# A change to a kernel

A Trainium2 kernel in raw Bass. Each change is traced through the code before it is run; then its result is given, and at the end why.

## The inputs

From the reference program:

~~~python
D_MODEL = 1024
BATCH = 1
SEQ = 512
DEPTH = 1
HEAD_DIM = 64
RWKV_WIDTH = D_MODEL // 2
RWKV_HEADS = RWKV_WIDTH // HEAD_DIM
DECAY_LORA = 64
ICLR_LORA = 64
RWKV_GN_EPS = 64e-5
NSA_WIDTH = D_MODEL // 4
NSA_HEADS = NSA_WIDTH // HEAD_DIM
N_BRANCH = 3
CMP_BLOCK = 32
CMP_STRIDE = 16
SEL_BLOCK = 64
SEL_TOPK = 16
WINDOW = 512
MEM_LEN = 256
MEM_WIDTH = D_MODEL // 4
MEM_HEADS = 4
MEM_HEAD_DIM = MEM_WIDTH // MEM_HEADS
MIX_WIDTH = RWKV_WIDTH + NSA_WIDTH + MEM_WIDTH
ROPE_THETA = 500000.0
ROPE_DIM = HEAD_DIM // 4
Q_BLOCK = 128
NORM_EPS = 1e-6
NEG_INF = -1e30
FORCE_SCORE = 1e4
RWKV_SIZES = (RWKV_WIDTH, RWKV_WIDTH, RWKV_WIDTH, RWKV_WIDTH, DECAY_LORA, ICLR_LORA)
NSA_SIZES = (NSA_WIDTH, NSA_WIDTH, NSA_HEADS * N_BRANCH) + (HEAD_DIM,) * 6
MEM_SIZES = (MEM_WIDTH, MEM_WIDTH)
RWKV_COLS = sum(RWKV_SIZES)
NSA_COLS = sum(NSA_SIZES)
MEM_COLS = sum(MEM_SIZES)
IN_COLS = RWKV_COLS + NSA_COLS + MEM_COLS
DEPTH_2 = 2
N_MIXERS = 2
N_HGRN_LAYERS = DEPTH_2 // 2
def setup_inputs(seed=0):
    out = dict(first_inputs(seed))
    for name, value in second_inputs(seed + 1).items():
        if name != "x":
            out[name + "_2"] = value
    return out
def setup_inputs(seed=0):
    import zlib
    import numpy as np
    out = dict(_drawn_inputs(seed))
    spreads = {}
    factors = {'rwkv_w_up': 8.0,
     'rwkv_k_k': 4.885,
     'rwkv_k_a': 3.099,
     'rwkv_ln_w': 4.143,
     'rwkv_ln_b': 8.0,
     'nsa_gate_b': 6.118,
     'nsa_out_g': 4.246,
     'mem_norm_g': 2.758,
     'mem_out_g': 4.009,
     'att_g_cq_2': 8.0,
     'att_w_iq_2': 3.383,
     'att_g_ik_2': 8.0,
     'att_b_ik_2': 8.0,
     'hgrn_lb_logits_2': 4.644,
     'hgrn_g_norm_2': 8.0}
    for name, (base, spread) in spreads.items():
        noise = np.random.default_rng([zlib.crc32(name.encode()), seed]).standard_normal(out[name].shape)
        drawn = base * np.exp(spread * noise) if base else spread * noise
        out[name] = jnp.asarray(drawn.astype(out[name].dtype))
    for name, factor in factors.items():
        out[name] = (out[name] * factor).astype(out[name].dtype)
    return out
~~~

## The kernel

This version passes the check below. Parts that the changes do not touch are left out, as marked.

~~~python
from contextlib import ExitStack
import numpy as np
import concourse.bass as bass
from concourse import mybir
F32 = mybir.dt.float32
F32R = mybir.dt.float32r
I32 = mybir.dt.int32
ALU = mybir.AluOpType
ACT = mybir.ActivationFunctionType
AX = mybir.AxisListType
P = 128
T = 512
QT = T // P
D = 1024
KT = D // P
HALVES = slice(0, 64), slice(64, P)
M = 256
HD = 64
# ... lines 19 to 22 left out
PR_R, PR_K, PR_V, PR_G, PR_WA = 0, 4, 8, 12, 16
PN_Q, PN_G, PN_C, PN_S, PN_W, PM_Q, PM_G = 17, 19, 21, 22, 23, 24, 26
# ... lines 25 to 32 left out
    at, plan = 0, {}
# ... lines 34 to 39 left out
PLAN, SLABS = stream_plan()
# ... lines 41 to 50 left out
class Ctx:
    def __init__(self, nc, ctx, aps):
        self.nc, self.ctx, self.a = nc, ctx, aps
        self.stage_sems = []
        self.bank = [ctx.enter_context(nc.psum_tensor(f"bank{i}", [P, T], F32)) for i in range(8)]
        self.ring = self.sb("ring", [P, RING, KT, P])
        self.slab_ready = [nc.alloc_semaphore(f"slab_ready{i}") for i in range(RING)]
        self.slab_cast = nc.alloc_semaphore("slab_cast")
        self.slab_split = nc.alloc_semaphore("slab_split")
        self.slab_done = nc.alloc_semaphore("slab_done")
    def sb(self, name, shape, dt=F32):
        return self.ctx.enter_context(self.nc.sbuf_tensor(name, shape, dt))
    def sem(self, name):
        self.stage_sems.append(self.nc.alloc_semaphore(name))
        return self.stage_sems[-1]
# ... lines 66 to 94 left out
    def cast_slab(self, act, n, i=0):
        act.wait_ge(self.slab_ready[n % RING], 16 * (n // RING + 1) + i * 16)
        if n >= self.held:
            act.wait_ge(self.slab_done, n - self.held + 1 + i * RING)
        act.activation(self.parts[:, self.place_of(n), 0, :, :], self.ring[:, n % RING, :, :], ACT.Copy).then_inc(self.slab_cast, 1)
    def split_slab(self, dve, n, i=0):
        dve.wait_ge(self.slab_cast, n + 1 + i * RING)
        dve.tensor_tensor(self.parts[:, self.place_of(n), 1, :, :], self.ring[:, n % RING, :, :],
                          self.parts[:, self.place_of(n), 0, :, :].bitcast(F32), ALU.subtract).then_inc(self.slab_split, 1)
# ... lines 104 to 118 left out
    for _ in range(n):
        pe.matmul(bank[:, 0:2 * P], con(c, "ident"), c.cst[:, 0:2, :], start=True, stop=True)
class TileParts:
    def __init__(self, c, tag, src, hi, lo):
        self.src, self.hi, self.lo = src, hi, lo
        self.cast, self.split = c.sem(f"{tag}_cast"), c.sem(f"{tag}_split")
    def scalar(self, act, k):
        act.activation(self.hi[:, k, :], self.src[:, k, :], ACT.Copy).then_inc(self.cast, 1)
    def vector(self, dve, k):
        dve.wait_ge(self.cast, k + 1)
        dve.tensor_tensor(self.lo[:, k, :], self.src[:, k, :], self.hi[:, k, :].bitcast(F32), ALU.subtract).then_inc(self.split, 1)
# ... lines 130 to 142 left out
def open_dense(c, parts, slab, act=None, dve=None):
# ... lines 144 to 154 left out
class Chain:
    def __init__(self, eng, sem):
        self.eng, self.sem, self.n = eng, sem, 0
    def link(self, ins):
        self.n += 1
        ins.then_inc(self.sem, 1)
        self.eng.wait_ge(self.sem, self.n)
def alloc(c):
# ... lines 163 to 165 left out
    c.cos = c.sb("cos", [P, T])
    c.sin = c.sb("sin", [P, T])
# ... lines 168 to 176 left out
    c.eps = c.sb("eps", [P, 4])
    shapes = dict(h=[P, KT, T], y=[P, KT, T], big=[P, HG_TILES, T], work=[P, 31 * T])
    with ExitStack() as plain:
        c.h, c.y, c.big, c.work = (plain.enter_context(c.nc.sbuf_tensor(n, s, F32)) for n, s in shapes.items())
# ... lines 181 to 183 left out
    c.maskf = c.big[:, 31, :]
    c.reset_in = c.nc.alloc_semaphore("reset_in")
def vec(c, name, m=0):
    j = VECS[name] + m
    return c.vecs[:, j:j + 1]
def con(c, name):
    return c.cst[:, CB[name], :]
def wk(c, at, *shape):
    n = int(np.prod(shape))
    v = c.work[:, at:at + n]
    if len(shape) == 1:
        return v
    names = "abcd"[:len(shape)]
    return v.rearrange(f"p ({' '.join(names)}) -> p {' '.join(names)}", **dict(zip(names[1:], shape[1:])))
# ... lines 198 to 203 left out
CH = 64
# ... lines 205 to 208 left out
def rwkv_rkv(c):
    return wk(c, 16 * T, 4, T)
def stage_in(c):
# ... lines 212 to 220 left out
    loaded, mem_loaded, consts, reset_in = c.sem("in_loaded"), c.sem("in_mem_loaded"), c.sem("in_consts"), c.sem("in_reset")
    squares, stats, roots, inverses = (c.sem(f"in_{n}") for n in ("squares", "stats", "roots", "inverses"))
    memh_ready, h_ready, mem_done, mem_out = (c.sem(f"in_{n}") for n in ("memh_ready", "h_ready", "mem_done", "mem_out"))
    gl_done, gl_out, scaled, omu_ready = (c.sem(f"in_{n}") for n in ("gl_done", "gl_out", "scaled", "omu_ready"))
    free = [c.sem(f"in_free{i}") for i in range(RING)]
    n_mem = PLAN["mem"]
    tables = 5
    ar, bk = rwkv_views(c)
    rkv = iclr = rwkv_rkv(c)
    n, excl, cum = (c.big[:, t:t + 4, :] for t in (17, 21, 25))
    tmp, inv = c.big[:, 29, :], c.big[:, 31, :]
    sig = [wk(c, (20 + m) * T, T) for m in range(3)] + [c.big[:, 30, :]]
    r, k, vv, wa = (c.big[:, t:t + 4, :] for t in (PR_R, PR_K, PR_V, PR_WA))
    sq_out, sums_made, root_out, inv_out, spread, n_out = (c.sem(f"rp_{x}") for x in
# ... lines 235 to 242 left out
    with nc.Block() as block:
# ... lines 244 to 337 left out
        def _(pe):
# ... lines 339 to 354 left out
            def key_spread(m):
# ... lines 356 to 359 left out
                pe.matmul(spread_banks[m % 2][:, :], con(c, "pick")[at, :], inv[at, :], start=True, stop=True,
                          tile_position=(32 * m, 0)).then_inc(spread, 1)
# ... lines 362 to 368 left out
            def bonus(m):
# ... lines 370 to 372 left out
                pe.matmul(rk_banks[m % 2][:, :], con(c, "blk"), iclr[:, m, :], start=True, stop=True).then_inc(rk_made, 1)
# ... lines 374 to 434 left out
        def _(dve):
            ch = Chain(dve, chain_s)
            dve.wait_ge(loaded, 16 * tables)
# ... lines 438 to 443 left out
            dve.wait_ge(norm.spread, 1)
# ... lines 445 to 448 left out
            def shift(i):
# ... lines 450 to 452 left out
                dve.wait_ge(scaled, i + 1)
                dve.scalar_tensor_tensor(c.big[:, t, 1:T], c.bank[i % RING][:, 0:T - 1], vec(c, "mu", t), c.big[:, t, 1:T],
                                         ALU.mult, ALU.add).then_inc(free[i % RING], 1)
            def key(m):
                dve.wait_ge(spread, m + 1)
# ... lines 458 to 475 left out
            def bonus_out(m):
                dve.wait_ge(rk_made, m + 1)
                dve.tensor_tensor(rkv[:, m, :], rk_banks[m % 2][:, :], vv[:, m, :], ALU.mult).then_inc(y_out, 1)
            for i in range(RW_HEAD):
                shift(i)
                if i == 2:
                    dve.wait_ge(roots, 1)
                    dve.reciprocal(root_m, root_m).then_inc(inverses, 1)
# ... lines 484 to 491 left out
                if i == 6:
                    dve.wait_ge(root_out, 1)
                    ch.link(dve.tensor_scalar(inv, inv, 1e-12, None, ALU.max))
                    dve.reciprocal(inv, inv).then_inc(inv_out, 1)
# ... lines 496 to 520 left out
def rwkv_levels():
    order = [(("ga", 0), ("gb", 0), ("ma", 0), ("mb", 0), ("vt", 0), ("bt", 0), ("et", 1), ("uy", 2)),
             (("p1", 0), ("x", 1), ("p1t", 0), ("xt", 1), ("sa", 2)),
             (("p2", 0), ("x2t", 1), ("p2t", 0), ("r2", 0), ("y", 2), ("st", 2)),
             (("p3t", 0), ("v1", 1), ("r3", 0), ("yt", 2)),
# ... lines 526 to 528 left out
        for names in order:
            levels.append([(n, s - lag) for n, lag in names if 0 <= s - lag < NCH and (n, s - lag) != ("st", NCH - 1)])
    return levels
DENSE_BANK = 5
# ... lines 533 to 538 stand in the diff
    flat = lambda x: x.rearrange("p a b -> p (a b)")
    gm = [flat(c.h[:, 2 * i:2 * i + 2, :]).rearrange("p (h t) -> p h t", h=8) for i in range(3)]
    w = c.h[:, 6, :]
    sv = [wk(c, 10240 + T * i, T) for i in range(3)]
    bt = [wk(c, 11776 + T * i, T) for i in range(3)]
    names = ("du", "dl", "ou", "r", "pa", "pat", "pb", "pbt", "et")
    buf = dict(zip(names, [c.big[:, i, :] for i in (*range(8), 28)]))
    u, ysb, st = (wk(c, 14336 + T * i, T) for i in range(3))
    yt = c.y[:, 0:4, :]
# ... lines 548 to 555 left out
    out_at, turn, before, held = {}, {}, {}, {}
    counts = {"dve": 0, "act": 0}
    for key in steps:
# ... lines 559 to 565 left out
        else:
            b = sum(1 for k2 in turn if k2[0] not in ("uy", "y")) % DENSE_BANK
            turn[key] = b
            before[key] = held.get(b)
# ... lines 570 to 576 stand in the diff
        e, n = out_at[key]
        eng.wait_ge(dve_out if e == "dve" else act_out, n)
    def need_made(eng, key):
        eng.wait_ge(made, made_at[key])
    def rows(ch):
        return HALVES[ch % 2]
    def heads(x, ch, h):
        return x[rows(ch), h * HD:(h + 1) * HD]
    def h8(x, ch):
        return x[rows(ch), :].rearrange("p (h t) -> p h t", h=8)
    def halves(key):
        return [bank(key)[HD * i:HD * i + HD, 0:4 * HD].rearrange("p (h t) -> p h t", h=4) for i in range(2)]
    def by_parity(x, at):
        v = x[at, :].rearrange("p (h t) -> p h t", h=8)
        return v[:, 0:8:2, :], v[:, 1:8:2, :]
# ... lines 592 to 598 stand in the diff
                for key in keys:
                    if before.get(key):
                        need(pe, *before[key])
# ... lines 602 to 634 left out
            def turned(ch):
                room(("vt", ch))
                for m in range(4):
                    at = (PR_V + m) * T + (ch - 1) * CH
                    src = c.big[:, :, :].rearrange("p a b -> p (a b)")[:, at:at + P]
# ... lines 640 to 794 left out
        def _(pool):
            mask = lambda n, at: con(c, n)[at, at].unsqueeze(1).to_broadcast([HD, 8, HD])
            b = buf
            for s in range(NCH + 2):
                if s < NCH:
# ... lines 800 to 810 left out
                    pool.tensor_tensor(h8(b["r"], s), h8(b["du"], s), mask("ident", rows(s)), ALU.add).then_inc(pool_in, 1)
# ... lines 812 to 817 left out
                        ins = pool.tensor_scalar(pcb[:, m * P:(m + 1) * P], con(c, "blk"), c.pc[:, m, s - 2:s - 1], None, ALU.mult)
                    ins.then_inc(pool_p, 1)
        @block.vector
        def _(dve):
# ... lines 822 to 831 left out
            for key in steps:
# ... lines 833 to 836 left out
                if name in ("ga", "gb"):
                    odd = name == "gb"
                    ins = dve.tensor_tensor(gm[ch % 3][:, odd:8:2, :], bank(key)[:, :].rearrange("p (h t) -> p h t", h=4),
                                            con(c, "gmask").unsqueeze(1).to_broadcast([P, 4, P]), ALU.mult)
                elif name in ("ma", "mb"):
                    odd = name == "mb"
# ... lines 843 to 859 left out
                elif name == "st":
# ... lines 861 to 863 left out
                    else:
                        need(dve, "st", ch - 1)
                        dve.tensor_tensor(st, bank(key)[:, :], st, ALU.add).then_inc(half, 1)
                        dve.wait_ge(half, ch)
# ... lines 868 to 871 left out
class Unit:
    def __init__(self, q, k, keys, mask, vals, keep=None):
        self.q, self.k, self.keys, self.mask, self.vals, self.keep = q, k, keys, mask, vals, keep
        self.parts = [(j * P, min(P, keys - j * P)) for j in range((keys + P - 1) // P)]
class Attend:
    SCORES, OUT = (0, 1, 2), (6, 7)
    WEIGHTS, TURNS = 5, 4
    TURN, SUM = 3, 4
    def __init__(self, c, tag, units, at, group, finishes, fill=None, turned=(3, 4, 5), aside=None, scale=HD ** -0.5):
        self.c, self.units, self.group, self.finishes, self.scale = c, units, group, finishes, scale
        self.fill, self.banks, self.aside = fill or {}, turned, aside
        sem = lambda n: c.sem(f"{tag}_{n}")
        self.scored, self.maxed, self.exped, self.kept = sem("scored"), sem("maxed"), sem("exped"), sem("kept")
        self.turned, self.copied = sem("turned"), sem("copied")
        self.summed, self.finished, self.chain = sem("summed"), sem("finished"), sem("chain")
        self.e = [wk(c, at + i * T, T) for i in range(self.WEIGHTS)]
        self.t = [wk(c, at + (self.WEIGHTS + i) * T, T) for i in range(self.TURNS)]
        n = len(units)
        self.low, self.den, self.inv = (wk(c, at + 9 * T, 3, 128)[:, i, 0:n] for i in range(3))
        self.kept_to = [sum(1 for u in units[:i + 1] if u.keep is not None) for i in range(n)]
        self.link = None
# ... lines 893 to 899 left out
    def tensor_turn(self, pe, n):
        c, units = self.c, self.units
# ... lines 902 to 931 left out
    def scalar_turn(self, act, n):
        units = self.units
# ... lines 934 to 947 left out
    def vector_turn(self, dve, n):
        units = self.units
        if self.link is None:
            self.link = Chain(dve, self.chain)
        ch = self.link
# ... lines 953 to 959 left out
        if 0 <= n - 1 < len(units) and units[n - 1].keep is not None:
            e = self.weights(n - 1)
            dve.wait_ge(self.exped, n)
            dve.tensor_tensor_reduce(e, e, units[n - 1].keep, 1.0, 0.0, ALU.mult, ALU.add, self.den[:, n - 1:n]).then_inc(self.kept, 1)
        if 0 <= n - self.SUM < len(units) and (n - self.SUM + 1) % self.group == 0:
            i, g = n - self.SUM, (n - self.SUM) // self.group
            self.wait_weights(dve, i)
            den, inv = (x[:, i + 1 - self.group:i + 1] for x in (self.den, self.inv))
            if units[i].keep is not None:
                ch.link(dve.tensor_scalar(den, den, 1e-30, None, ALU.max))
            ch.link(dve.reciprocal(inv, den))
            dve.wait_ge(self.summed, i + 1)
            pv = self.c.bank[self.OUT[g % 2]][:, 0:self.group * HD].rearrange("p (h d) -> p h d", d=HD)
            self.finishes[g](dve, ch, pv, inv).then_inc(self.finished, 1)
    def turns(self):
        return range(len(self.units) + self.SUM)
NC = (T - 32) // 16 + 1
def nsa_padded(c):
# ... lines 978 to 1113 stand in the diff
    y_out = c.sem("na_y_out")
    tmp = wk(c, 15616, 4, HD)
    units, finishes = [], []
    def spread(x):
        return x.unsqueeze(2).to_broadcast([P, 4, HD])
    def gated(q, b):
        def finish(dve, ch, pv, inv):
            g, dst = coef[:, (q * 3 + b) * 4:(q * 3 + b) * 4 + 4], out[:, q, 0:4, :]
            ch.link(dve.tensor_tensor(g, inv, c.gate[:, q, :].rearrange("p (h b) -> p h b", b=3)[:, :, b], ALU.mult))
            if b == 0:
                return dve.tensor_tensor(dst, pv, spread(g), ALU.mult)
# ... lines 1125 to 1127 left out
    def plain(q):
        def finish(dve, ch, pv, inv):
            return dve.tensor_tensor(out[:, q, 4:8, :], pv, spread(inv), ALU.mult)
        return finish
    for q in range(QT):
        cols, keys = slice(q * P, (q + 1) * P), (q + 1) * P
        causal = c.maskf[:, (QT - 1 - q) * P:T]
        sel, win = ((x[:, 0:keys], odd[:, i, 0:keys]) for i, x in enumerate((ks, kw)))
        units += [Unit(c.big[:, PN_Q + h // 2, cols], kc[:, h % 2, :], NC, cmask[:, 0, q, :], [vc[0:NC, :]], keep=cmask[:, 1, q, :])
                  for h in range(4)]
        units += [Unit(qr[:, h // 2, cols], sel[h % 2], keys, causal, [vs[:, j, :] for j in range(q + 1)]) for h in range(4)]
        units += [Unit(c.big[:, PM_Q + h // 2, cols], km[:, h % 2, h // 2, :], M, c.maskf[:, 0:M],
# ... lines 1140 to 1148 stand in the diff
        def _(sp):
            c.load_slabs(sp, PLAN["out"] + RING, PLAN["out"] + MIX_TILES)
        @block.tensor
        def _(pe):
            for n in at.turns():
                at.tensor_turn(pe, n)
            for q in range(QT):
                pe.wait_ge(o_sem, 4 + q)
                for m in range(4):
                    mm = pe.transpose(c.bank[q][:, m * P:(m + 1) * P],
                                      out[:, q, 2 * m:2 * m + 2, :].rearrange("p h d -> p (h d)"), con(c, "ident"))
# ... lines 1160 to 1176 stand in the diff
            dve.tensor_tensor(flat(sq), out, out, ALU.mult).then_inc(o_sem, 1)
            dve.wait_ge(o_sem, 1)
            dve.tensor_reduce(ssq, sq.rearrange("p q (h d) -> p (q h) d", d=HD), AX.X, ALU.add).then_inc(o_sem, 1)
            dve.wait_ge(root, 1)
            dve.reciprocal(ssq, ssq).then_inc(o_sem, 1)
            dve.wait_ge(o_sem, 3)
            for q in range(QT):
                dve.tensor_tensor(out[:, q, :, :], out[:, q, :, :], ssq[:, 8 * q:8 * q + 8].unsqueeze(2).to_broadcast([P, 8, HD]),
                                  ALU.mult).then_inc(o_sem, 1)
            for q in range(QT):
                dve.wait_ge(turned, q + 1)
                for m in range(4):
                    g = vec(c, "nsa_g", m) if m < 2 else vec(c, "mem_g", m - 2)
# ... lines 1190 to 1200 stand in the diff
    def turn_of(self, n):
        m, x = divmod(n - self.FIRST, self.EVERY)
        return (m, x) if 0 <= m < MIX_TILES and x < self.SPAN else None
    def tensor(self, pe, n):
        if self.turn_of(n) is None:
            return
        c = self.c
        m, x = self.turn_of(n)
        slab, last = self.slab + m // 2, 3 * self.HALF - 1
        if x == 0 and m % 2 == 0:
            c.slab_wait(pe, slab)
            if m:
                c.slab_done_wait(pe, slab - 1)
        elif x == 0:
            pe.wait_ge(self.added, m // 2 + 1)
        for d in (2 * x, 2 * x + 1):
            k, part = divmod(d, 3)
            if m == 0 and part == 0:
                self.y.wait(pe, k)
            w, y = c.slab_parts(slab, m % 2 * self.HALF + k), self.y.tile(k)
            mm = pe.matmul(c.bank[self.BANK][:, :], w[part // 2], y[part % 2], start=d == 0, stop=d == last, skip_group_check=True)
# ... lines 1222 to 1246 stand in the diff
            dve.tensor_tensor(c.x[:, m, :], c.x[:, m, :], c.bank[self.BANK][:, :], ALU.add)\
               .then_inc(c.slab_done if m % 2 else self.added, 1)
ALPHA = 4 ** 0.25
def wait_tile(eng, added, m):
# ... lines 1251 to 1254 left out
class Norm:
    def __init__(self, c, tag, squares, at, kind, g, b=None, eps=1):
        self.squares = squares
        self.c, self.kind, self.g, self.b, self.eps = c, kind, g, b, eps
        sem = lambda n: c.sem(f"{tag}_{n}")
        self.sq_out, self.sums, self.root, self.small = sem("sq_out"), sem("sums"), sem("root"), sem("small")
        self.spread, self.chain = sem("spread"), sem("norm_chain")
        self.x_added, self.sq_added = sem("x_added"), sem("sq_added")
        self.acc = wk(c, at * T, 2, T)
        self.st = wk(c, 0, 8, QT)
    def scalar_square(self, act, added, m):
        wait_tile(act, added, m)
        act.activation(self.squares[:, m, :], self.c.x[:, m, :], ACT.Square).then_inc(self.sq_out, 1)
    def pool(self, pool):
        for m in range(1, KT - 1):
            pool.wait_ge(self.sq_out, m + 1)
# ... lines 1271 to 1281 left out
    def tensor(self, pe, added):
# ... lines 1283 to 1299 left out
        pe.wait_ge(self.sq_out, KT)
        sums(c.bank[1], self.squares[:, KT - 1, :], False).then_inc(self.sums, 1)
        warm(c, pe, c.bank[4], 4)
        pe.wait_ge(self.small, 1)
        for j, row in enumerate((4, 5)[:2 if self.kind == "ln" else 1]):
# ... lines 1305 to 1307 left out
            mm.then_inc(self.spread, 1)
    def scalar(self, act, ahead=None):
        c, st = self.c, self.st
        act.wait_ge(self.root, 1)
        act.activation(st[:, 3, :], st[:, 2, :], ACT.Sqrt, bias=c.eps[:, self.eps:self.eps + 1]).then_inc(self.root, 1)
        if ahead:
            for n in range(PARTS):
                c.cast_slab(act, ahead + n)
    def vector(self, dve, ahead=None):
        c, st = self.c, self.st
        ch = Chain(dve, self.chain)
        dve.wait_ge(self.sums, 1)
        if self.kind == "ln":
            ch.link(dve.tensor_scalar(st[:, 0, :], c.bank[0][:, 0:QT], 1.0 / D, None, ALU.mult))
            ch.link(dve.tensor_tensor(st[:, 1, :], st[:, 0, :], st[:, 0, :], ALU.mult))
            dve.wait_ge(self.sums, 2)
            dve.scalar_tensor_tensor(st[:, 2, :], c.bank[1][:, 0:QT], 1.0 / D, st[:, 1, :], ALU.mult, ALU.subtract)\
               .then_inc(self.root, 1)
        else:
            dve.tensor_scalar(st[:, 2, :], c.bank[1][:, 0:QT], 1.0 / D, None, ALU.mult).then_inc(self.root, 1)
        dve.wait_ge(self.root, 2)
        ins = dve.reciprocal(st[:, 4, :], st[:, 3, :])
        if self.kind == "ln":
            ch.link(ins)
            ins = dve.scalar_tensor_tensor(st[:, 5, :], st[:, 0, :], -1.0, st[:, 4, :], ALU.mult, ALU.mult)
        ins.then_inc(self.small, 1)
        if ahead:
            for n in range(PARTS):
                c.split_slab(dve, ahead + n)
class Apply:
    def __init__(self, c, tag, parts=True):
        self.c, self.n, self.parts = c, c.norm, parts
        self.scaled, self.normed, self.final, self.split = (c.sem(f"{tag}_{n}") for n in ("scaled", "normed", "final", "split"))
        self.cast = c.sem(f"{tag}_x_cast")
    def vector(self, dve):
        c, n = self.c, self.n
        if n.kind == "rms":
            for k in range(KT):
                dve.scalar_tensor_tensor(c.x[:, k, :], c.x[:, k, :], vec(c, n.g[0], n.g[1] + k), c.bank[2][:, :],
                                         ALU.mult, ALU.mult).then_inc(self.normed, 1)
            return
        for k in range(KT + 1):
            if k < KT:
                dve.tensor_tensor(c.x[:, k, :], c.x[:, k, :], c.bank[2][:, :], ALU.mult).then_inc(self.scaled, 1)
            if k >= 1:
                dve.wait_ge(self.scaled, k)
                dve.tensor_tensor(c.x[:, k - 1, :], c.x[:, k - 1, :], c.bank[3][:, :], ALU.add).then_inc(self.normed, 1)
    def scalar(self, act):
        c, n = self.c, self.n
        for k in range(KT):
            act.wait_ge(self.normed, k + 1)
            if n.kind == "rms":
                act.activation(c.hr[:, k, :], c.x[:, k, :], ACT.Copy).then_inc(self.final, 1)
                continue
            affine = dict(bias=vec(c, n.b[0], n.b[1] + k), scale=vec(c, n.g[0], n.g[1] + k))
            if self.parts:
                act.activation(c.hr[:, k, :], c.x[:, k, :], ACT.Identity, **affine).then_inc(self.cast, 1)
                act.wait_ge(self.cast, k + 1)
            act.activation(c.x[:, k, :], c.x[:, k, :], ACT.Identity, **affine).then_inc(self.final, 1)
# ... lines 1367 to 1375 left out
    def wait_banks(self, pe):
        pe.wait_ge(self.normed, KT)
# ... lines 1378 to 1381 left out
def stage_project(c, tag, slab, alpha, norm, next_parts, src=None):
# ... lines 1383 to 1429 left out
def stage_out(c):
    tag, half = "out", KT // 2
    slab, slabs = PLAN["out"] + half, MIX_TILES // 2
# ... lines 1433 to 1489 left out
def stage_ffn(c, layer):
# ... lines 1491 to 1497 left out
    silu, prod = wk(c, T, 2, T), wk(c, 3 * T, 2, T)
# ... lines 1499 to 1609 left out
IH = 8
# ... lines 1611 to 1623 left out
def stage_dsa_in(c):
# ... lines 1625 to 1627 left out
    sem = lambda n: c.sem(f"di_{n}")
    loaded, tab, sins, free, chain, chain_a = sem("loaded"), sem("tab"), sem("sins"), sem("free"), sem("chain"), sem("chain_a")
    raw_out, sq_made, sq_out, root_out, normed, kin = (sem(n) for n in ("raw_out", "sq_made", "sq_out", "root_out", "normed", "kin"))
    q_made, q_out, rot_made, cosd, roped, dup, misc, wi_made = (sem(n) for n in
# ... lines 1632 to 1639 left out
    sq = wk(c, 16 * T, 3, T)
    wwi = wk(c, 19 * T, KT, IH)
    tables = ((c.cos[:, :], c.sin[:, :], "inv_q"), (cosi, sini, "inv_i"))
# ... lines 1643 to 1646 left out
    with nc.Block() as block:
# ... lines 1648 to 1762 left out
        def _(pool):
# ... lines 1764 to 1775 left out
            for n in range(UQ_TILES):
                pool.wait_ge(q_out, n + 1)
                dst = v["q"][:, n, :] if n < 8 else v["qi"][:, n - 8, :]
                pool.tensor_tensor(dst, raw[:, n % 4, :], c.cos[:, :] if n < 8 else cosi, ALU.mult).then_inc(cosd, 1)
        @block.vector
        def _(dve):
# ... lines 1782 to 1823 left out
            for n in range(UQ_TILES):
                dst = v["q"][:, n, :] if n < 8 else v["qi"][:, n - 8, :]
# ... lines 1826 to 1832 left out
def stage_dsa(c):
    nc = c.nc
    v = dsa_views(c)
    sem = lambda n: c.sem(f"ix_{n}")
    made, relu_out, taken, chain = sem("made"), sem("relu_out"), sem("taken"), sem("chain")
# ... lines 1838 to 1841 left out
    items = [(q, h) for q in late for h in range(IH)]
    out = c.h[:, :, :].rearrange("p a b -> p (a b)").rearrange("p (q h d) -> p q h d", q=QT, d=HD)
    turned = c.sem("da_o_turned")
    units, finishes = [], []
# ... lines 1846 to 1856 left out
    fill = {n: 1 if n > 16 else 2 for n in range(4, len(units))} | {3: 10, 16: 6}
    at = Attend(c, "da", units, 8 * T, 8, finishes, fill)
    with nc.Block() as block:
# ... lines 1860 to 1886 left out
        def _(dve):
# ... lines 1888 to 1902 left out
            def pick(n):
# ... lines 1904 to 1919 left out
SUB = 16
# ... lines 1921 to 1925 left out
def stage_hgrn(c):
    nc = c.nc
    n0 = PLAN["hg"]
    sem = lambda n: c.sem(f"hg_{n}")
    chain, fg_out, ln_out, k_out, diff_out, exp_out, clear, lb_s = (sem(n) for n in
        ("chain", "fg_out", "ln_out", "k_out", "diff_out", "exp_out", "clear", "lb"))
    qe_out, qc_out, ke_out, ki_out, at_out, state_out, y_out, sq_out = (sem(n) for n in
        ("qe_out", "qc_out", "ke_out", "ki_out", "at_out", "state_out", "y_out", "sq_out"))
    vt_made, kt_made, a_made, u_made, o_made, sum_made, spread, v_out, kt_out, root, small, tile_out = (sem(n) for n in
        ("vt_made", "kt_made", "a_made", "u_made", "o_made", "sum_made", "spread", "v_out", "kt_out", "root", "small", "tile_out"))
    two = lambda at: [wk(c, at + T * i, T) for i in range(2)]
    b, eb, qe, ke, qc, vt, kt, at, sq = (two(2 * T * i) for i in range(9))
# ... lines 1938 to 2298 left out
    inv = np.float32(500000.0) ** (-np.arange(half, dtype=np.float32) / np.float32(half))
    ang = positions[None, :].astype(np.float32) * inv[:, None]
    cos = np.ones((P, len(positions)), np.float32)
    sin = np.zeros((P, len(positions)), np.float32)
# ... lines 2303 to 2328 left out
    cosn, sinn = _rope(8, np.arange(T))
# ... lines 2330 to 2338 left out
        "cpos": np.tile(i["nsa_cmp_pos"][0].T, (2, 1)),
        "cw1": np.concatenate([i[n][0].reshape(32, HD, HD).transpose(1, 0, 2) for n in ("nsa_cmp_k_w1", "nsa_cmp_v_w1")]),
        "cw2k": np.tile(i["nsa_cmp_k_w2"][0], (1, 2)), "cw2v": i["nsa_cmp_v_w2"][0],
# ... lines 2342 to 2353 left out
def kernel(**inputs):
# ... lines 2355 to 2358 left out
    for name, a in pack({n: np.asarray(v) for n, v in inputs.items()}).items():
        arrays[f"in_{name}"] = np.ascontiguousarray(a)
        aps[name] = nc.dram_tensor(f"in_{name}", a.shape, mybir.dt.from_np(a.dtype), kind="ExternalInput").ap()
# ... lines 2362 to 2365 left out
~~~

## The check

Each version is built for the chip and then run in the instruction-level simulator with its race detector on. The run must end, and the outputs must be finite and agree with the reference within bounds. A version can fail by a data race, a semaphore race, a deadlock, NaN or inf, wrong values, a read of memory that it has not written, or a refusal by the build. The simulator fills memory that was never written with NaN and refuses most reads of bytes that still belong to an earlier tile.

## Change 1, to the kernel above

~~~diff
--- before.py
+++ after.py
@@ -533,6 +533,13 @@
 PAIRS = KT // 2
 def first_level(j):
     return 9 * j // 2
+def nsa_tables(c):
+    small = c.big[:, 30, :]
+    v = dict(cosn=c.cos[:, :], sinn=c.big[:, 29, :], maskf=c.maskf, cpos=small[:, 256:288], cw2k=small[0:HD, 288:416],
+             cw2v=small[0:HD, 416:480])
+    v["cw1"] = c.y[:, 4:8, :].rearrange("p a b -> p (a b)").rearrange("p (l d) -> p l d", l=32)
+    v["cmask"] = small[:, 0:2 * QT * NC].rearrange("p (a q j) -> p a q j", a=2, q=QT)
+    return v
 def stage_rwkv_chunks(c):
     nc = c.nc
     ar, bk = rwkv_views(c)
@@ -570,7 +577,7 @@
             held[b] = key
     made, dve_out, act_out, pool_in, pool_p = (c.sem(f"rc_{n}") for n in
                                                ("products_made", "vector_out", "scalar_out", "pool_split", "pool_decay"))
-    started, half = c.sem("rc_started"), c.sem("rc_state_half")
+    tables, half = c.sem("rc_tables"), c.sem("rc_state_half")
     def bank(key):
         return c.bank[turn[key]]
     def need(eng, *key):
@@ -592,7 +599,10 @@
     with nc.Block() as block:
         @block.sync
         def _(sp):
+            for name, dst in nsa_tables(c).items():
+                sp.dma_start(dst, c.a[name]).then_inc(tables, 16)
             c.load_slabs(sp, n_ns + RING, PLAN["out"] + RING)
+            sp.wait_ge(tables, 16 * len(nsa_tables(c)))
         @block.tensor
         def _(pe):
             def room(*keys):
@@ -978,136 +988,105 @@
     return wk(c, 14592, 2, 2, M), wk(c, 13568, 2, T)
 def stage_middle(c):
     nc, a = c.nc, c.a
-    yt, rkv = c.y[:, 0:4, :], rwkv_rkv(c)
-    mean_made, centred, sq_out, var_made, root_out, scaled, affine, silu, ch_s = (c.sem(f"ro_{n}") for n in
-        ("mean_made", "centred", "sq_out", "var_made", "root_out", "scaled", "affine", "silu", "chain"))
+    rkv = rwkv_rkv(c)
+    tab = nsa_tables(c)
+    cos, sin, pos, w1, w2k, w2v = (tab[n] for n in ("cosn", "sinn", "cpos", "cw1", "cw2k", "cw2v"))
     qr, ks, kw = wk(c, 0, 2, T), wk(c, 1024, T), wk(c, 1536, T)
     vs, vw = wk(c, 2048, QT, HD), wk(c, 2304, QT, HD)
-    w1, ub, pos = wk(c, 2560, 32, HD), wk(c, 4608, 32, NC), wk(c, 5632, 32)
-    w2k, w2v, hc = wk(c, 5664, P), wk(c, 5792, HD), wk(c, 12000, 2, NC)
+    ub, hc = wk(c, 4608, 32, NC), wk(c, 12000, 2, NC)
     kc, vc = wk(c, 5856, 2, NC), wk(c, 5952, HD)
     km, odd = nsa_padded(c)
     padded, x_loaded = c.sem("np_padded"), c.sem("np_x_loaded")
-    loaded, rot, cosd, sind, roped, dup, vt_made = (c.sem(f"np_{n}") for n in
-        ("loaded", "rot", "cosd", "sind", "roped", "dup", "vt_made"))
+    rot, cosd, sind, roped, dup, vt_made, vt_out = (c.sem(f"np_{n}") for n in
+        ("rot", "cosd", "sind", "roped", "dup", "vt_made", "vt_out"))
     ub_out, h_made, h_out, kv_made = (c.sem(f"np_{n}") for n in ("ub_out", "h_made", "h_out", "kv_made"))
-    pairs = [(c.big[:, PN_Q, :], qr[:, 0, :], P), (c.big[:, PN_Q + 1, :], qr[:, 1, :], P),
-             (c.big[0:HD, PN_S, :], ks[0:HD, :], HD), (c.big[0:HD, PN_W, :], kw[0:HD, :], HD)]
+    pairs = [(c.big[0:HD, PN_S, :], ks[0:HD, :], HD), (c.big[0:HD, PN_W, :], kw[0:HD, :], HD),
+             (c.big[:, PN_Q, :], qr[:, 0, :], P), (c.big[:, PN_Q + 1, :], qr[:, 1, :], P)]
     with nc.Block() as block:
         @block.sync
         def _(sp):
-            for dst, src in ((c.cos[:, :], a["cosn"]), (c.sin[:, :], a["sinn"]), (c.maskf[:, :], a["maskf"]),
-                             (pos, a["cpos"]), (w1, a["cw1"]), (w2k[0:HD, :], a["cw2k"]), (w2v[0:HD, :], a["cw2v"]),
-                             (wk(c, 6016, 2, QT, NC), a["cmask"])):
-                sp.dma_start(dst, src).then_inc(loaded, 16)
             for i in range(KT // 2):
                 sp.dma_start(c.x[:, 2 * i:2 * i + 2, :], a["xt"][:, 2 * i:2 * i + 2, :]).then_inc(x_loaded, 16)
             for i, x in enumerate((ks, kw)):
-                sp.wait_ge(roped, 3 + i)
+                sp.wait_ge(roped, 1 + i)
                 sp.dma_start(odd[HD:P, i, :], x[0:HD, :]).then_inc(dup, 16)
             sp.wait_ge(dup, 32)
             sp.wait_ge(x_loaded, 16 * (KT // 2))
         @block.tensor
         def _(pe):
-            for m in range(4):
-                pe.matmul(c.bank[m][:, :], con(c, "blk"), yt[:, m, :], start=True, stop=True).then_inc(mean_made, 1)
             for i, (src, _, n) in enumerate(pairs):
                 pe.matmul(c.bank[4 + i][0:n, :], con(c, "rot_q")[0:n, 0:n], src, start=True, stop=True).then_inc(rot, 1)
-            for m in range(4):
-                pe.wait_ge(sq_out, m + 1)
-                pe.matmul(c.bank[m][:, :], con(c, "blk"), c.h[:, m, :], start=True, stop=True).then_inc(var_made, 1)
             for i, t in enumerate((PN_S, PN_W)):
-                pe.wait_ge(sind, i + 1)
                 for q in range(QT):
-                    mm = pe.transpose(c.bank[4 + i][:, q * P:(q + 1) * P], c.big[:, t, q * P:(q + 1) * P], con(c, "ident"))
+                    mm = pe.transpose(c.bank[2 + i][:, q * P:(q + 1) * P], c.big[:, t, q * P:(q + 1) * P], con(c, "ident"))
                 mm.then_inc(vt_made, 1)
             pe.wait_ge(ub_out, 1)
-            pe.wait_ge(sind, 4)
-            for i in range(2):
-                rows = slice(HD * i, HD * i + HD)
-                for l in range(32):
-                    mm = pe.matmul(c.bank[6 + i][0:HD, 0:NC], w1[rows, l, :], ub[rows, l, :], start=l == 0, stop=l == 31)
-                mm.then_inc(h_made, 1)
+            for l in range(32):
+                for i, rows in enumerate(HALVES):
+                    mm = pe.matmul(c.bank[i][0:HD, 0:NC], w1[rows, l, :], ub[rows, l, :], start=l == 0, stop=l == 31)
+                    if l == 31:
+                        mm.then_inc(h_made, 1)
             pe.wait_ge(h_out, 2)
-            pe.matmul(c.bank[6][:, 64:64 + NC], w2k[0:HD, :], hc[0:HD, 0, :], start=True, stop=True).then_inc(kv_made, 1)
-            pe.matmul(c.bank[7][0:NC, 64:128], hc[0:HD, 1, :], w2v[0:HD, :], start=True, stop=True).then_inc(kv_made, 1)
+            pe.matmul(c.bank[0][:, 64:64 + NC], w2k, hc[0:HD, 0, :], start=True, stop=True).then_inc(kv_made, 1)
+            pe.matmul(c.bank[1][0:NC, 64:128], hc[0:HD, 1, :], w2v, start=True, stop=True).then_inc(kv_made, 1)
         @block.scalar
         def _(act):
-            for g in (*range(PR_G, PR_G + 4), PN_G, PN_G + 1, PM_G, PM_G + 1):
-                act.activation(c.big[:, g, :], c.big[:, g, :], ACT.Silu).then_inc(silu, 1)
             for m in range(4):
-                act.wait_ge(centred, m + 1)
-                act.activation(c.h[:, m, :], yt[:, m, :], ACT.Square).then_inc(sq_out, 1)
-            for m in range(4):
-                act.wait_ge(var_made, m + 1)
-                act.activation(c.h[:, 4 + m, :], c.bank[m][:, :], ACT.Sqrt, bias=c.eps[:, 2:3], scale=1.0 / HD).then_inc(root_out, 1)
-            for i, (t, v) in enumerate(((PN_S, vs), (PN_W, vw))):
+                act.activation(rkv[:, m, :], rkv[:, m, :], ACT.Identity, bias=vec(c, "ln_b", m))
+            for i, v in enumerate((vs, vw)):
                 act.wait_ge(vt_made, i + 1)
-                act.activation(v, c.bank[4 + i][:, :].rearrange("p (q d) -> p q d", q=QT)[:, :, HD:P], ACT.Copy)
-            for m in range(4):
-                act.wait_ge(scaled, m + 1)
-                act.activation(yt[:, m, :], yt[:, m, :], ACT.Identity, bias=vec(c, "ln_b", m), scale=vec(c, "ln_w", m))\
-                   .then_inc(affine, 1)
+                act.activation(v, c.bank[2 + i][:, :].rearrange("p (q d) -> p q d", q=QT)[:, :, HD:P], ACT.Copy)
+            for g in (PR_G, PR_G + 1):
+                act.activation(c.big[:, g, :], c.big[:, g, :], ACT.Silu)
             for i in range(2):
                 act.wait_ge(h_made, i + 1)
-                act.activation(hc[0:HD, i, :], c.bank[6 + i][0:HD, 0:NC], ACT.Silu).then_inc(h_out, 1)
+                act.activation(hc[0:HD, i, :], c.bank[i][0:HD, 0:NC], ACT.Silu).then_inc(h_out, 1)
+            for g in (PR_G + 2, PR_G + 3):
+                act.activation(c.big[:, g, :], c.big[:, g, :], ACT.Silu)
             act.wait_ge(kv_made, 1)
             act.wait_ge(padded, 1)
             for i, half in enumerate(HALVES):
-                act.activation(kc[half, i, :], c.bank[6][half, 64:64 + NC], ACT.Copy)
+                act.activation(kc[half, i, :], c.bank[0][half, 64:64 + NC], ACT.Copy)
             act.wait_ge(kv_made, 2)
-            act.activation(vc[0:NC, :], c.bank[7][0:NC, 64:128], ACT.Copy)
+            act.activation(vc[0:NC, :], c.bank[1][0:NC, 64:128], ACT.Copy)
+            for g in (PN_G, PN_G + 1, PM_G, PM_G + 1):
+                act.activation(c.big[:, g, :], c.big[:, g, :], ACT.Silu)
         @block.gpsimd
         def _(pool):
             ch = Chain(pool, padded)
             ch.link(pool.memset(kc, 0.0))
+            ch.link(pool.memset(odd[0:HD, :, :], 0.0))
             for x in (ks, kw):
                 ch.link(pool.memset(x[HD:P, :], 0.0))
-            ch.link(pool.memset(odd[0:HD, :, :], 0.0))
             for i, half in enumerate(HALVES):
                 ch.link(pool.memset(km[HALVES[1 - i], i, :, :], 0.0))
                 ch.link(pool.tensor_copy(km[half, i, :, :], c.km[half, :, :]))
-            pool.wait_ge(loaded, 16 * 8)
-            for i, (src, dst, n) in enumerate(pairs):
-                pool.tensor_tensor(dst, src, c.cos[0:n, :], ALU.mult).then_inc(cosd, 1)
+        def rope_sum(dve, i):
+            _, dst, n = pairs[i]
+            dve.wait_ge(sind, i + 1)
+            dve.wait_ge(cosd, i + 1)
+            dve.tensor_tensor(dst, dst, c.big[0:n, i, :], ALU.add).then_inc(roped, 1)
         @block.vector
         def _(dve):
-            ch = Chain(dve, ch_s)
-            for m in range(4):
-                dve.wait_ge(mean_made, m + 1)
-                dve.scalar_tensor_tensor(yt[:, m, :], c.bank[m][:, :], -1.0 / HD, yt[:, m, :], ALU.mult, ALU.add)\
-                   .then_inc(centred, 1)
-            dve.wait_ge(loaded, 16 * 8)
             src = c.big[:, PN_C, :]
             for l0 in (0, 16):
                 ins = dve.tensor_tensor(ub[:, l0:l0 + 16, :], src[:, l0:l0 + 16 * NC].rearrange("p (j l) -> p l j", l=16),
                                         pos[:, l0:l0 + 16].unsqueeze(2).to_broadcast([P, 16, NC]), ALU.add)
             ins.then_inc(ub_out, 1)
-            for i, (_, dst, n) in enumerate(pairs):
-                b = c.big[0:n, i, :]
+            for i, (src, dst, n) in enumerate(pairs):
+                dve.tensor_tensor(dst, src, cos[0:n, :], ALU.mult).then_inc(cosd, 1)
                 dve.wait_ge(rot, i + 1)
-                dve.tensor_tensor(b, c.bank[4 + i][0:n, :], c.sin[0:n, :], ALU.mult).then_inc(sind, 1)
-            for i, (_, dst, n) in enumerate(pairs):
-                dve.wait_ge(sind, i + 1)
-                dve.wait_ge(cosd, i + 1)
-                dve.tensor_tensor(dst, dst, c.big[0:n, i, :], ALU.add).then_inc(roped, 1)
-            for m in range(4):
-                dve.wait_ge(root_out, m + 1)
-                dve.wait_ge(sq_out, m + 1)
-                ch.link(dve.reciprocal(c.h[:, 4 + m, :], c.h[:, 4 + m, :]))
-                dve.tensor_tensor(yt[:, m, :], yt[:, m, :], c.h[:, 4 + m, :], ALU.mult).then_inc(scaled, 1)
-            dve.wait_ge(silu, 4)
-            for m in range(4):
-                dve.wait_ge(affine, m + 1)
-                ch.link(dve.tensor_tensor(c.y[:, m, :], yt[:, m, :], rkv[:, m, :], ALU.add))
-                dve.tensor_tensor(c.y[:, m, :], c.y[:, m, :], c.big[:, PR_G + m, :], ALU.mult)
+                dve.tensor_tensor(c.big[0:n, i, :], c.bank[4 + i][0:n, :], sin[0:n, :], ALU.mult).then_inc(sind, 1)
+                if i:
+                    rope_sum(dve, i - 1)
+            rope_sum(dve, 3)
 def stage_nsa(c):
     nc, a = c.nc, c.a
     qr, ks, kw = wk(c, 0, 2, T), wk(c, 1024, T), wk(c, 1536, T)
     vs, vw = wk(c, 2048, QT, HD), wk(c, 2304, QT, HD)
     kc, vc = wk(c, 5856, 2, NC), wk(c, 5952, HD)
     km, odd = nsa_padded(c)
-    cmask = wk(c, 6016, 2, QT, NC)
+    cmask = nsa_tables(c)["cmask"]
     out = wk(c, 6272, QT, 8, HD)
     coef, ssq, o_sem, sq_sem, root, turned = wk(c, 8320, P), wk(c, 8448, QT * 8), *(c.sem(f"na_{n}") for n in
                                                                                      ("o", "sq", "root", "o_turned"))
@@ -1140,9 +1119,13 @@
                        [c.vm[:, j, h * HD:(h + 1) * HD] for j in range(2)]) for h in range(4)]
         units += [Unit(qr[:, h // 2, cols], win[h % 2], keys, causal, [vw[:, j, :] for j in range(q + 1)]) for h in range(4)]
         finishes += [gated(q, 0), gated(q, 1), plain(q), gated(q, 2)]
-    head = OutHead(c)
-    fill = {n: 12 if n == 0 else 1 for n in range(len(units)) if n == 0 or head.turn_of(n + Attend.TURN) is None}
-    at = Attend(c, "na", units, 8576, 4, finishes, fill, (3, 4), head.tensor)
+    groups = GroupNorm(c)
+    head = OutHead(c, groups)
+    def aside(pe, n):
+        groups.tensor(pe, n)
+        head.tensor(pe, n)
+    fill = {n: 6 if n == 0 else 1 for n in range(len(units)) if n + Attend.TURN not in (8, 9, 10, 11) and head.turn_of(n + Attend.TURN) is None}
+    at = Attend(c, "na", units, 8576, 4, finishes, fill, (3, 4), aside)
     sq = wk(c, 8576, QT, 8 * HD)
     with nc.Block() as block:
         @block.sync
@@ -1160,17 +1143,17 @@
                 mm.then_inc(turned, 1)
         @block.scalar
         def _(act):
-            head.scalar(act, None)
             for n in at.turns():
                 at.scalar_turn(act, n)
+                groups.scalar(act, n)
                 head.scalar(act, n)
             act.wait_ge(o_sem, 2)
             act.activation(ssq, ssq, ACT.Sqrt, bias=c.eps[:, 0:1], scale=1.0 / HD).then_inc(root, 1)
         @block.vector
         def _(dve):
-            head.vector(dve, None)
             for n in at.turns():
                 at.vector_turn(dve, n)
+                groups.vector(dve, n)
                 head.vector(dve, n)
             dve.wait_ge(at.finished, len(finishes))
             flat = lambda x: x.rearrange("p q (h d) -> p q h d", d=HD)
@@ -1190,11 +1173,70 @@
                     gate = (PN_G if m < 2 else PM_G - 2) + m
                     dve.scalar_tensor_tensor(c.y[:, 4 + m, q * P:(q + 1) * P], c.bank[q][:, m * P:(m + 1) * P], g,
                                              c.big[:, gate, q * P:(q + 1) * P], ALU.mult, ALU.mult)
+class GroupNorm:
+    BANK, SPREAD = 5, 8
+    def __init__(self, c):
+        self.c = c
+        self.y, self.rkv = c.y[:, 0:4, :], rwkv_rkv(c)
+        self.sq, self.inv = c.h[:, 4:8, :], c.big[:, 8, :]
+        sem = lambda n: c.sem(f"gn_{n}")
+        self.mean_made, self.centred, self.sq_out, self.var_made = sem("mean_made"), sem("centred"), sem("sq_out"), sem("var_made")
+        self.root_out, self.inv_out, self.spread, self.normed = sem("root_out"), sem("inv_out"), sem("spread"), sem("normed")
+        self.done, self.chain = sem("done"), sem("chain")
+        self.link = None
+    def tensor(self, pe, n):
+        c, b = self.c, self.c.bank[self.BANK]
+        if n < 4:
+            if n:
+                pe.wait_ge(self.centred, n)
+            pe.matmul(b[:, :], con(c, "blk"), self.y[:, n, :], start=True, stop=True).then_inc(self.mean_made, 1)
+        elif n == 5:
+            pe.wait_ge(self.centred, 4)
+            for m in range(4):
+                pe.wait_ge(self.sq_out, m + 1)
+                mm = pe.matmul(b[32 * m:32 * m + 32, :], con(c, "blk")[:, 0:P:4], self.sq[:, m, :], start=True, stop=True)
+            mm.then_inc(self.var_made, 1)
+        elif 0 <= n - self.SPREAD < 4:
+            m = n - self.SPREAD
+            pe.wait_ge(self.inv_out, 2)
+            if m:
+                pe.wait_ge(self.normed, m)
+            rows = slice(32 * m, 32 * m + 32)
+            pe.matmul(b[:, :], con(c, "pick")[rows, :], self.inv[rows, :], start=True, stop=True,
+                      tile_position=(32 * m, 0)).then_inc(self.spread, 1)
+    def scalar(self, act, n):
+        c = self.c
+        if 1 <= n <= 4:
+            act.wait_ge(self.centred, n)
+            act.activation(self.sq[:, n - 1, :], self.y[:, n - 1, :], ACT.Square).then_inc(self.sq_out, 1)
+        elif n == 6:
+            act.wait_ge(self.var_made, 1)
+            act.activation(self.inv, c.bank[self.BANK][:, :], ACT.Sqrt, bias=c.eps[:, 2:3], scale=1.0 / HD).then_inc(self.root_out, 1)
+    def vector(self, dve, n):
+        c, b = self.c, self.c.bank[self.BANK]
+        if self.link is None:
+            self.link = Chain(dve, self.chain)
+        ch = self.link
+        if n < 4:
+            dve.wait_ge(self.mean_made, n + 1)
+            dve.scalar_tensor_tensor(self.y[:, n, :], b[:, :], -1.0 / HD, self.y[:, n, :], ALU.mult, ALU.add).then_inc(self.centred, 1)
+        elif n in (6, 7):
+            dve.wait_ge(self.root_out, 1)
+            half = self.inv[:, M * (n - 6):M * (n - 5)]
+            dve.reciprocal(half, half).then_inc(self.inv_out, 1)
+        elif 0 <= n - self.SPREAD < 4:
+            m = n - self.SPREAD
+            y = self.y[:, m, :]
+            dve.wait_ge(self.spread, m + 1)
+            dve.tensor_tensor(y, y, b[:, :], ALU.mult).then_inc(self.normed, 1)
+            dve.wait_ge(self.normed, m + 1)
+            ch.link(dve.scalar_tensor_tensor(y, y, vec(c, "ln_w", m), self.rkv[:, m, :], ALU.mult, ALU.add))
+            dve.tensor_tensor(y, y, c.big[:, PR_G + m, :], ALU.mult).then_inc(self.done, 1)
 class OutHead:
-    FIRST, EVERY, SPAN, HALF = 2, 8, 6, KT // 2
+    FIRST, EVERY, SPAN, HALF = 12, 7, 6, KT // 2
     BANK = 5
-    def __init__(self, c):
-        self.c, self.slab = c, PLAN["out"]
+    def __init__(self, c, groups):
+        self.c, self.slab, self.groups = c, PLAN["out"], groups
         c.place_parts(0, c.bigr)
         self.y = TileParts(c, "oh_y", c.y, c.hr, c.yr)
         self.made, self.added = c.sem("oh_made"), c.sem("oh_added")
@@ -1222,25 +1264,17 @@
         if d == last:
             mm.then_inc(self.made, 1)
     def scalar(self, act, n):
-        if n is None:
-            self.c.cast_slab(act, self.slab)
-            for k in range(2):
-                self.y.scalar(act, k)
-        elif n in (0, 1):
-            self.y.scalar(act, n + 2)
-        elif n in (4, 20, 36):
-            self.c.cast_slab(act, self.slab + 1 + n // 16)
+        if 9 <= n < 13:
+            act.wait_ge(self.groups.done, n - 8)
+            self.y.scalar(act, n - 9)
+        if n in (8, 14, 27, 41):
+            self.c.cast_slab(act, self.slab + (8, 14, 27, 41).index(n))
     def vector(self, dve, n):
         c = self.c
-        if n is None:
-            c.split_slab(dve, self.slab)
-            for k in range(2):
-                self.y.vector(dve, k)
-            return
-        if n in (0, 1):
-            self.y.vector(dve, n + 2)
-        elif n in (5, 21, 37):
-            c.split_slab(dve, self.slab + 1 + n // 16)
+        if 10 <= n < 14:
+            self.y.vector(dve, n - 10)
+        if n in (9, 15, 28, 42):
+            c.split_slab(dve, self.slab + (9, 15, 28, 42).index(n))
         m, x = divmod(n - self.FIRST - self.SPAN, self.EVERY)
         if 0 <= m < MIX_TILES and x == 0:
             dve.wait_ge(self.made, m + 1)
~~~

### Trace

1. The hunks, in order.
 - `nsa_tables`: views on `c.cos`, big tiles 29, 30 and 31, and y tiles 4 to 7.
 - `stage_rwkv_chunks`: semaphore `started` becomes `tables`; the sync queue loads eight tables and waits for them.
 - `stage_middle`: the group norm leaves; rope, compression and gates are reordered; bank indices change; `rkv` gets `ln_b` added in place.
 - `stage_nsa`: `cmask` moves to big tile 30; `GroupNorm` is created and run beside `Attend` and `OutHead`.
 - `GroupNorm`: bank 5, y tiles 0 to 3, h tiles 4 to 7, big tile 8, `rkv`.
 - `OutHead`: `FIRST` 12, `EVERY` 7, and new turns for casts and splits.

2. Table shapes. NC = (512-32)//16+1 = 31, so `cmask` takes 2*4*31 = 248 columns of tile 30. `cpos` takes 256:288, `cw2k` 288:416 and `cw2v` 416:480. None overlap and all fit in 512. `cw1` needs 32*64 = 2048 columns, which is exactly y tiles 4 to 7.

3. Does the chunk stage still use those destinations? Its printed buffers include big 0 to 7 and 28, y 0 to 3, h, and work from 10240 upward. `tmp`, `sig[3]` and `inv` of `stage_in` occupy big 29, 30 and 31, but in the earlier Block. Other uses in the chunk stage would be in omitted lines; the printed ones leave the tables alone. The final `sp.wait_ge(tables, 16 * len(nsa_tables(c)))` asks for 128, the full count of eight DMAs. The Trainium skill's DMA page says only the full count means that all data landed, and 128 is that count.

4. `stage_middle`, TensorE. Rotations go to banks 4 to 7, transposes of PN_S and PN_W to banks 2 and 3, and compression to banks 0 and 1. The two l-loops now interleave, but each accumulates in its own bank, so one start flag does not clear the other's bits. Later `kv` products write columns 64:95 of bank 0 and 64:128 of bank 1 after `h_out` reaches 2, when ScalarE has read columns 0:31. Distinct columns and a completed first group leave nothing to lose.

5. Rope by hand. i=0: `cosd` 1, wait `rot` 1, `sind` 1. i=1: the same to 2, then `rope_sum(0)` waits for `sind` 1 and `cosd` 1. At the end `rope_sum(3)` waits for 4. The new pair order puts ks and kw first, so sync's waits `roped` 1 and 2 match. Could the sine product in `c.big[0:n, i, :]` disturb a source? Sources are tiles 17, 18, 23 and 24, while the products use tiles 0 to 3. The SBUF inputs of these operations start at partition 0.

6. The removed waits on `silu` and `affine` served the group norm in the same Block. The gates are now read by the next stage. GroupNorm's semaphores replace the group norm's other waits; its operands need a memory check across the stages.

7. GroupNorm sequencing. Turn 0: mean matmul into bank 5, DVE waits `mean_made` 1, then `centred` 1. Turn 1: PE waits `centred` 1 before bank 5 is reused. Turn 5: PE waits `centred` 4 and each `sq_out`; four outputs of 32 rows fill bank 5. Turn 6: ScalarE takes the root, then DVE inverts 256 columns at turns 6 and 7. Turns 8 to 11: spread, then PE waits `normed` m before the next. OutHead first uses bank 5 at turn 12; its `self.y.wait` depends on y parts cast after `done`, which follow the last `normed`. The bank order closes.

8. Parts and y. HALF is 4, so `OutHead` handles k from 0 to 3. Its ScalarE turn 9 waits `done` 1, which DVE sets at turn 8. The split at DVE turn 10 waits that cast. Turns 12 and 13 are the last in the same way. Slab casts at 8, 14, 27 and 41 precede the splits at 9, 15, 28 and 42. Slab turns at 12, 26, 40 and 54 follow those splits. No cycle appears in the printed waits.

9. Does `rkv` survive until GroupNorm reads it? `rwkv_rkv` returns `wk(c, 16 * T, 4, T)`, work columns 8192 to 10240. In `stage_middle` the printed work views end at 6016, or start at 12000 or above, so `rkv` plus `ln_b` is intact at the end of that stage.

10. In `stage_nsa`, `out` is 6272 to 8320, `coef` 8320 to 8448, `ssq` 8448 to 8480. `Attend` is built at 8576, with `self.e = [wk(c, at + i * T, T) ...]` for five tiles: 8576, 9088, 9600, 10112 and 10624. So e[0], e[1] and e[2] lie wholly inside `rkv`, and e[3] covers 10112 to 10240 of it. Previously `rkv` was consumed in `stage_middle`, before these buffers came alive.

11. When are they written? At turn n the DVE line for kept units waits `exped` n and multiplies `self.weights(n - 1)` in place. Thus by turn 4 weights of units 0 to 3 exist, 31 columns each in the e tiles. The gated finish of group 0 comes at n = 3 + 4 = 7 and writes `coef[:, 0:4]`, columns 8320 to 8324, which is `rkv[:, 0, 128:132]`. GroupNorm reads `self.rkv[:, 0, :]`, columns 8192 to 8704, at turn 8 on the same DVE queue, after that write.

12. Could the overwritten columns be restored or unused? The read is `scalar_tensor_tensor(y, y, vec(c, "ln_w", m), self.rkv[:, m, :], ALU.mult, ALU.add)`, over all 512 columns. No copy of `rkv` is printed, and the addresses are unchanged by the diff. Gate coefficients and attention weights are therefore added in place of the bonus term, for many token columns. These are finite values, and the sums go on through the gate to the output projection.

13. Are the foreign writes also unordered with the reads? ScalarE's exps of units 0 to 3 are ordered by `exped` on DVE; `coef` is DVE's own write, which `ch.link` waits for. Later units, such as 6 and 8, depend on the omitted body of `tensor_turn` and `scalar_turn`: PE's earlier turns and `root_out` probably chain most exps ahead of the reads. A race there is possible but not shown.

14. Weighing. Tables, banks and semaphores close. The overlap of `rkv` with `coef` and the weight tiles is certain on every schedule and gives finite, wrong sums. A data race on the same bytes ranks second, since its deciding waits are left out. The forecast is wrong values.

Verdict before the run: it gives wrong values (chance of passing: 6 in 100).

### Result

The version failed with a data race.

~~~text
PsumBankConflict: PSUM bank conflict (core 0): DVE READ(bank5) and the earlier PE WRITE(bank5) both use PSUM bank 5, partitions 0-31, and nothing orders them: the earlier instruction is PE instruction #2359 and engine DVE is only synchronized with PE instructions through #2348.
Prior Instruction I-4492 :  PE Matmult out=[dt.float32@bank5_set:[[512, 128], [1, 512]]] in=[dt.float32r@h_parts_set:[[4096, 128], [1, 512]], dt.float32r@big_parts_set+1024:[[16384, 128], [1, 128]]] start_tensor_calc=False stop_tensor_calc=False tile_size=(128, 128) tile_position=(0, 0) 
Current Instruction I-5698 : DVE TensorTensor wait:S[gn_spread]>=4 out=[dt.float32@y_set+1536:[[4096, 128], [1, 512]]] in=[dt.float32@y_set+1536:[[4096, 128], [1, 512]], dt.float32@bank5_set:[[512, 128], [1, 512]]] op=AluOpType.mult  update:S[gn_normed]++1
~~~

## Trying a fix

The message pairs DVE's `gn_spread` 4 product, reading bank 5 and y tile 3 at turn 11, with PE #2359, an `OutHead` matmul of slab low part with y tile 0. DVE knows PE only through #2348. Step 7 erred: at turn 12 `self.y.wait(pe, 0)` covers tile 0, cast after `done` 1, not after `normed` 4. `FIRST = 12` on the shared `BANK` 5 set it off. PE must wait for `normed` 4 before its first output product; `OutHead.tensor` holds that for any turn numbering. Steps 10 to 12 found a second fault: `rkv` lies under `coef` and the weight tiles. The biased copy needs a home that lives on: work columns 2560 to 4608, vacated by `w1`, hold exactly its 2048.

~~~diff
--- before.py
+++ after.py
@@ -1033,5 +1033,5 @@
         def _(act):
             for m in range(4):
-                act.activation(rkv[:, m, :], rkv[:, m, :], ACT.Identity, bias=vec(c, "ln_b", m))
+                act.activation(wk(c, 2560, 4, T)[:, m, :], rkv[:, m, :], ACT.Identity, bias=vec(c, "ln_b", m))
             for i, v in enumerate((vs, vw)):
                 act.wait_ge(vt_made, i + 1)
@@ -1178,5 +1178,5 @@
     def __init__(self, c):
         self.c = c
-        self.y, self.rkv = c.y[:, 0:4, :], rwkv_rkv(c)
+        self.y, self.rkv = c.y[:, 0:4, :], wk(c, 2560, 4, T)
         self.sq, self.inv = c.h[:, 4:8, :], c.big[:, 8, :]
         sem = lambda n: c.sem(f"gn_{n}")
@@ -1250,4 +1250,6 @@
         m, x = self.turn_of(n)
         slab, last = self.slab + m // 2, 3 * self.HALF - 1
+        if m == 0 and x == 0:
+            pe.wait_ge(self.groups.normed, 4)
         if x == 0 and m % 2 == 0:
             c.slab_wait(pe, slab)
~~~

The fourth `normed` follows DVE's last group-norm read of bank 5 and needs only PE's turn 11 spread, so the wait at turn 12 orders the banks without a cycle. Columns 2560 to 4608 touch neither `vw`, ending at 2560, nor `ub`, starting at 4608, and no printed attention buffer. The remaining risk is a left-out line that uses those columns or the new table tiles, or another fault hidden behind the conflict; passing is likelier than not. Chance of passing: 80 in 100.

The patched version passed the check.

The pass bears out both repairs together; the patched version was not run on a chip. No run tested the `rkv` move alone, so its need rests on the printed addresses. The wait cures the conflict; PE's work queued behind it waits too. "needs only PE's turn 11 spread" is false: DVE's queue first waits for ScalarE's cast of tile 0 at turn 10. Nor does the wait serve "any turn numbering": with `FIRST` below 11 it would stand ahead of the fourth spread in PE's queue and deadlock. The layout behind "slab low part" rests on left-out lines.

## Why change 1 failed

The PSUM page of the Trainium skill gives the first rule: a PE write and a DVE read of the same bank and 32-partition quadrant need an order between them. Before the change the group norm ran in `stage_middle`, a Block before `OutHead` existed, so the two never met in bank 5.

A chip can be harmed: d=0 has `start=True` and overwrites spread data still to be read, and an overlapping access raises `PSUM_COLLISION` with wrong reads by that page.

The second rule is lifetime: work columns may be reused only after their last reader. `rkv` used to be consumed in `stage_middle`, before `coef` and the weights of `Attend` were written over it. With the read moved to turns 8 to 11, those ordered writes come first, so no race report need show them; the sums would just be wrong.

The trace in hindsight. Step 7 went wrong: "its `self.y.wait` depends on y parts cast after `done`, which follow the last `normed`". It treated `done` as one event. Step 8 itself says that ScalarE turn 9 waits for `done` 1, set at DVE turn 8. Setting DVE turn 10 (split of tile 0) beside DVE turn 11 (last group-norm read of bank 5) would have shown the gap. Step 14's "Tables, banks and semaphores close" is false as to the banks, and its forecast of wrong values missed the data race that the check reported. Step 5 also misnumbers the rope sources: `PN_S` and `PN_W` are tiles 22 and 23, so the sources are 17, 18, 22 and 23; they still lie apart from tiles 0 to 3.

Steps 9 to 12 found a second fault that the printed addresses support. Its effect on values was not run, as the race was reported first. The patched version lacks it, since its biased copy lies outside `coef` and the weight tiles.

To carry over. When one PSUM bank passes from one user to the next, check that the new user's first write is ordered after the last access of the old one; a counted semaphore reached by an earlier tile does not by itself give that order. When a read moves to a later stage, check also what is written over its bytes before it.
